# A change to a kernel

A Trainium2 kernel in Tile. Each change is traced through the code before it is run; then its result is given, and at the end why.

## The inputs

From the reference program:

~~~python
D_MODEL = 2048
BATCH = 1
SEQ = 256
DEPTH = 1
DEC_BATCH = 1
DEC_SEQ = 32
PAST_LEN = 512
CHUNK = 64
D_POOL = 1024
POOL_WINDOWS = (2, 4, 8, 16)
N_POOL_GROUPS = 4
POOL_GROUP = D_POOL // N_POOL_GROUPS
POOL_HIST = max(POOL_WINDOWS) - 1
D_SSD = 2048
SSD_HEAD_DIM = 64
SSD_HEADS = D_SSD // SSD_HEAD_DIM
SSD_GROUPS = 2
HEADS_PER_GROUP = SSD_HEADS // SSD_GROUPS
D_STATE = 128
SSD_CONV = 4
CONV_DIM = D_SSD + 2 * SSD_GROUPS * D_STATE
D_MIX = D_POOL + D_SSD
D_IN_PROJ = D_POOL + D_SSD + CONV_DIM + SSD_HEADS
D_FF = 5632
FFN_CONV = 3
EPS = 1e-6
kernel_name = "pool_ssd_hybrid_streaming_step"
_drawn_inputs = setup_inputs
def setup_inputs(seed: int = 0) -> dict:
    key = jax.random.key(seed)
    ks = jax.random.split(key, 32)
    f32 = jnp.float32
    nrm = lambda k, shape, sc: jax.random.normal(k, shape, f32) * sc
    gain = lambda k, shape: 1.0 + 0.1 * jax.random.normal(k, shape, f32)
    dt0 = jnp.exp(jax.random.uniform(ks[10], (DEPTH, SSD_HEADS), f32, np.log(1e-3), np.log(1e-1)))
    return {
        "x_prompt": nrm(ks[0], (BATCH, SEQ, D_MODEL), 1.0),
        "x_sample": nrm(ks[1], (DEC_BATCH, DEC_SEQ, D_MODEL), 1.0),
        "cache_pool": nrm(ks[2], (DEPTH, DEC_BATCH, POOL_HIST, D_POOL), 1.0),
        "state_ssd_conv": nrm(ks[3], (DEPTH, DEC_BATCH, SSD_CONV - 1, CONV_DIM), 1.0),
        "state_ssd": nrm(ks[4], (DEPTH, DEC_BATCH, SSD_HEADS, SSD_HEAD_DIM, D_STATE), 0.1),
        "state_ffn_conv": nrm(ks[5], (DEPTH, DEC_BATCH, FFN_CONV - 1, 2 * D_FF), 1.0),
        "norm_mix_pre": gain(ks[6], (DEPTH, D_MODEL)),
        "w_in": nrm(ks[7], (DEPTH, D_MODEL, D_IN_PROJ), D_MODEL ** -0.5),
        "w_pool": nrm(ks[8], (DEPTH, N_POOL_GROUPS, POOL_GROUP, POOL_GROUP), POOL_GROUP ** -0.5),
        "pool_scale": gain(ks[9], (DEPTH, D_POOL)),
        "ssd_conv_w": nrm(ks[11], (DEPTH, SSD_CONV, CONV_DIM), SSD_CONV ** -0.5),
        "ssd_conv_b": nrm(ks[12], (DEPTH, CONV_DIM), 0.02),
        "ssd_dt_bias": dt0 + jnp.log(-jnp.expm1(-dt0)),
        "ssd_a_log": jnp.log(jax.random.uniform(ks[13], (DEPTH, SSD_HEADS), f32, 1.0, 16.0)),
        "ssd_d": gain(ks[14], (DEPTH, SSD_HEADS)),
        "ssd_norm": gain(ks[15], (DEPTH, D_SSD)),
        "w_out": nrm(ks[16], (DEPTH, D_MIX, D_MODEL), D_MIX ** -0.5),
        "norm_mix_post": gain(ks[17], (DEPTH, D_MODEL)),
        "norm_ffn_pre": gain(ks[18], (DEPTH, D_MODEL)),
        "w_up": nrm(ks[19], (DEPTH, D_MODEL, 2 * D_FF), D_MODEL ** -0.5),
        "ffn_conv_w": nrm(ks[20], (DEPTH, FFN_CONV, 2 * D_FF), FFN_CONV ** -0.5),
        "ffn_conv_b": nrm(ks[21], (DEPTH, 2 * D_FF), 0.02),
        "w_down": nrm(ks[22], (DEPTH, D_FF, D_MODEL), D_FF ** -0.5),
        "norm_ffn_post": gain(ks[23], (DEPTH, D_MODEL)),
    }
def setup_inputs(seed=0):
    import zlib
    import numpy as np
    out = dict(_drawn_inputs(seed))
    spreads = {}
    factors = {'ffn_conv_b': 3.462}
    for name, (base, spread) in spreads.items():
        noise = np.random.default_rng([zlib.crc32(name.encode()), seed]).standard_normal(out[name].shape)
        drawn = base * np.exp(spread * noise) if base else spread * noise
        out[name] = __import__('jax').numpy.asarray(drawn.astype(out[name].dtype))
    for name, factor in factors.items():
        out[name] = (out[name] * factor).astype(out[name].dtype)
    return out
~~~

## The kernel

This version passes the check below. Parts that the changes do not touch are left out, as marked.

~~~python
from contextlib import ExitStack
import concourse.bass as bass
import concourse.tile as tile
from concourse import mybir
from concourse._compat import with_exitstack
from concourse.masks import make_identity
F32 = mybir.dt.float32
F32R = mybir.dt.float32r
AF = mybir.ActivationFunctionType
ALU = mybir.AluOpType
AX = mybir.AxisListType
PSUM = bass.MemoryType.PSUM
DRAM = bass.MemoryType.DRAM
P = 128
TC = {"schedule_with_timeline_sim": True}
D_MODEL = 2048
NP_ = 256
NS = 32
NT = NP_ + NS
D_POOL = 1024
D_SSD = 2048
CONV = 2560
HEADS = 32
D_FF = 5632
EPS = 1e-6
KD = D_MODEL // P
NX = D_SSD // P
NF = D_FF // P
NXC = CONV // P
NU = D_POOL // P
BLK = ((0, P), (P, P), (NP_, NS))
WINDOWS = (2, 4, 8, 16)
HALF = NF // 2
MW = 416
EVAC = 100
FIRST = ((0, 1), (1, 1), (2, 1), (3, 1), (4, 2), (6, 2), (8, 2), (10, 3), (13, 3))
STORES = {3: 0, 9: 4, 15: 10}
BUSY = (7, 5)
PARAMETERS = 6
XS_RATE = (0, 0, 1, 0, 1, 0, 1, 0)
Z_RATE = (1, 0, 1, 1, 0, 1, 1, 0)
TAIL = NT - P
@with_exitstack
def body(
    ctx: ExitStack,
    tc: tile.TileContext,
    x_prompt,
    x_sample,
    cache_pool,
    state_ssd_conv,
    state_ssd,
    state_ffn_conv,
    norm_mix_pre,
    w_in,
    w_pool,
    pool_scale,
    ssd_conv_w,
    ssd_conv_b,
    ssd_dt_bias,
    ssd_a_log,
    ssd_d,
    ssd_norm,
    w_out,
    norm_mix_post,
    norm_ffn_pre,
    w_up,
    ffn_conv_w,
    ffn_conv_b,
    w_down,
    norm_ffn_post,
    y_prompt,
    y_sample,
    new_pool_p,
    new_pool_s,
    new_sconv_p,
# ... lines 76 to 80 left out
):
    nc = tc.nc
    act, dve, pool, pe, sp = nc.scalar, nc.vector, nc.gpsimd, nc.tensor, nc.sync
    def rows(ap):
        return ap.rearrange("o (t p) -> (o t) p", p=P)
    def rows3(ap):
        return ap.rearrange("o r (t p) -> (o r t) p", p=P)
    def rows4(ap):
        return ap.rearrange("o b r (t p) -> (o b r t) p", p=P)
    const = ctx.enter_context(tc.tile_pool(name="const", bufs=1))
    wpool = ctx.enter_context(tc.tile_pool(name="wpool", bufs=4))
    apool = ctx.enter_context(tc.tile_pool(name="apool", bufs=16))
    bpool = ctx.enter_context(tc.tile_pool(name="bpool", bufs=20))
    acc_ps = ctx.enter_context(tc.tile_pool(name="acc_ps", bufs=5, space=PSUM))
    aux_ps = ctx.enter_context(tc.tile_pool(name="aux_ps", bufs=3, space=PSUM))
    dram = ctx.enter_context(tc.tile_pool(name="dram", bufs=1, space=DRAM))
    def aux(shape, name):
        return aux_ps.tile(shape, F32, tag="aux", name=name)
    def atile(name):
        return apool.tile([P, 2, NT], F32R, tag="a", name=name)
    def btile(name):
        return bpool.tile([P, NT], F32, tag="b", name=name)
    def split_from(a, src, scale=None):
        if scale is None:
            act.activation(a[:, 0, :], src, AF.Copy)
            dve.tensor_tensor(a[:, 1, :], src, a[:, 0, :].bitcast(F32), op=ALU.subtract)
        else:
            return (
                act.activation(a[:, 0, :], src, AF.Copy, scale=scale),
                dve.scalar_tensor_tensor(
                    a[:, 1, :], src, scale, a[:, 0, :].bitcast(F32), op0=ALU.mult, op1=ALU.subtract
                ),
            )
    ahead = [0]
    def fetch_w(view, kb, nk, c0, nc_, pin=False):
        raw = wpool.tile([P, nk, nc_], F32, tag="raw", name="raw")
        with tc.high_priority(offset=ahead[0]):
            ins = sp.dma_start(out=raw, in_=view[:, kb : kb + nk, c0 : c0 + nc_])
            if pin:
                tc.keep_in_program_order(ins)
        return raw
    def split_w(raw, kb, nk, nc_, after=(), pin=False):
        out = []
        step = min(nk, 1024 // nc_)
        for k in range(0, nk, step):
            n = min(step, nk - k)
            hi = wpool.tile([P, n, nc_], F32R, tag="hi", name="whi")
            lo = wpool.tile([P, n, nc_], F32R, tag="lo", name="wlo")
            with ExitStack() as order:
                order.enter_context(tc.high_priority(offset=ahead[0]))
                for ins in after:
                    order.enter_context(tc.issue_after(ins.ins))
                parts = (
                    act.activation(hi, raw[:, k : k + n, :], AF.Copy),
                    dve.tensor_tensor(lo, raw[:, k : k + n, :], hi.bitcast(F32), op=ALU.subtract),
                )
                if pin:
                    for ins in parts:
                        tc.keep_in_program_order(ins)
            out.append([(kb + k + i, hi[:, i, :], lo[:, i, :]) for i in range(n)])
        return out
    def split_narrow(raw, kb, nk, nc_, pin):
        pin = tc.keep_in_program_order if pin else lambda ins: ins
        both = xin.tile([P, nk, 2, nc_], F32R, tag="both", bufs=2, name="both")
        pin(act.activation(both[:, :, 0, :], raw, AF.Copy))
        pin(dve.tensor_tensor(both[:, :, 1, :], raw, both[:, :, 0, :].bitcast(F32), op=ALU.subtract))
        return [(kb + k, both[:, k, :, :].rearrange("p r c -> p (r c)")) for k in range(nk)]
    def mm3(out, wh, wl, a, start, stop):
        pe.matmul(out, wh, a[:, 0, :], start=start, stop=False)
        pe.matmul(out, wh, a[:, 1, :], start=False, stop=False)
        pe.matmul(out, wl, a[:, 0, :], start=False, stop=stop)
    def project(view, groups, acts, ksplit, before=None, done=None, spare=(), hold=(), behind=None):
        n_all = sum(-(-w // P) for _, w in groups)
        accs = [acc_ps.tile([P, NT], F32, tag="acc", name="acc") for m in range(n_all - len(spare))]
        accs.extend(spare)
        k_first, k_last = ksplit[0][0], ksplit[-1][0] + ksplit[-1][1] - 1
        after = before(*ksplit[0]) if before else None
        for i, (kb, n) in enumerate(ksplit):
            raws = [fetch_w(view, kb, n, c0, w) for c0, w in groups]
            nxt = None
            if before and i + 1 < len(ksplit):
                nxt = before(*ksplit[i + 1])
            m0 = 0
            for raw, (c0, w) in zip(raws, groups):
                parts = split_w(raw, kb, n, w, ((after or ()) if m0 else ()) + (hold if i else ()))
                for q, part in enumerate(parts):
                    for m in range(w // P):
                        c = slice(m * P, (m + 1) * P)
                        with ExitStack() as order:
                            if behind and part[-1][0] == k_last and m0 + m + 1 == n_all:
                                order.enter_context(tc.issue_after(behind[-1].ins))
                            for k, hi, lo in part:
                                mm3(accs[m0 + m], hi[:, c], lo[:, c], acts[k], k == k_first, k == k_last)
                        if done and i + 1 == len(ksplit) and q + 1 == len(parts):
                            done(m0 + m, accs[m0 + m])
                m0 += w // P
            after = nxt
        return accs
    def blocks_out(d, t, src, pool_):
        s = pool_.tile([P, NT], F32, tag="blocks", bufs=1, name="blocks")
        dve.transpose(s, src)
        dv = d[:, t * P : (t + 1) * P].rearrange("(j r) (i f) -> i r j f", r=32, f=32)
        for i in range(4):
            sp.dma_start(out=dv[i], in_=s[32 * i : 32 * (i + 1), :].rearrange("r (j f) -> r j f", f=32))
    K16 = [(0, 8), (8, 8)]
    ident = const.tile([P, P], F32, name="ident")
    make_identity(nc, ident)
    ones = const.tile([P, P], F32, name="ones")
    pool.memset(ones, 1.0)
    tri = const.tile([P, P], F32, name="tri")
# ... lines 191 to 194 left out
    xin = start.enter_context(tc.tile_pool(name="xin", bufs=1))
    busy = xin.tile([P, NT], F32R, name="busy")
    for o, n in BLK:
        tc.keep_in_program_order(dve.tensor_copy(busy[:, o : o + n], ones[:, 0:n]))
    xs_ = xin.tile([P, D_MODEL], F32, name="xs_")
    tc.keep_in_program_order(dve.memset(xs_[: P - NS, : 2 * P], 0.0))
    eps_t = const.tile([P, 1], F32, name="eps_t")
    pool.memset(eps_t, EPS)
    warm = const.tile([P, 1], F32, name="warm")
    rec = const.tile([P, 16], F32, name="rec")
    for t in range(16):
        pool.memset(rec[:, t : t + 1], 1.0 / (t + 1))
    scan_one = const.tile([HEADS, NT], F32, name="scan_one")
# ... lines 208 to 211 left out
    NE = 4
    ebuf = []
    for i in range(NE):
        e = const.tile([P, 326], F32, name=f"ebuf{i}")
        pool.memset(e, 0.0)
        ebuf.append(e)
    g0_in = xin.tile([KD, P], F32, name="g0_in")
    act.dma_start(out=g0_in, in_=rows(norm_mix_pre))
    pb_in = xin.tile([108, P], F32, name="pb_in")
# ... lines 221 to 224 left out
    xt = xin.tile([P, 2, D_MODEL], F32, name="xt")
    tc.keep_in_program_order(act.dma_start(out=xs_[P - NS :, : 2 * P], in_=x_sample[0][:, : 2 * P]))
    tc.keep_in_program_order(act.activation(warm, eps_t, AF.Copy))
    busy_ps = aux([P, NT], "busy_ps")
    def keep_busy(n):
        for _ in range(n):
            tc.keep_in_program_order(pe.matmul(busy_ps, busy[:, 0:P], busy, start=True, stop=True))
    xpv = x_prompt.rearrange("o (b p) d -> p (o b) d", p=P)
    pa_in = xin.tile([124, P], F32, name="pa_in")
# ... lines 234 to 237 left out
    pc_in = xin.tile([120, P], F32, name="pc_in")
    pool.dma_start(out=pc_in, in_=rows4(cache_pool))
    hp = const.tile([HEADS, 3], F32, name="hp")
    for i, v in enumerate((ssd_dt_bias, ssd_a_log, ssd_d)):
        pool.dma_start(out=hp[:, i : i + 1], in_=v.rearrange("o h -> h o"))
    pf_in = xin.tile([NF * 2, 6, P], F32, name="pf_in")
# ... lines 244 to 248 left out
    def columns(src, n, name):
        o = const.tile([P, n], F32, name=name)
        p_ = aux([P, n], "pt")
        pe.transpose(p_, src, ident[:n, :n])
        dve.tensor_copy(o, p_)
        return o
    keep_busy(BUSY[0])
    g_mix_pre = columns(g0_in, KD, "g0")
    xn = []
    xT = xin.tile([P, KD, NT], F32, name="xT")
    xT_d = dram.tile([P, KD, NT], F32, name="xT_d")
    def input_load(kb, n):
        c = slice(kb * P, (kb + n) * P)
        tc.keep_in_program_order(sp.dma_start(out=xt[:, :, c], in_=xpv[:, :, c]))
    def input_tile(t):
        p_ = aux([P, NT], "pt")
        c = slice(t * P, (t + 1) * P)
        pin = tc.keep_in_program_order if t < 4 else lambda ins: ins
        pin(pe.transpose(p_[:, 0:P], xt[:, 0, c], ident))
        pin(pe.transpose(p_[:, P:NP_], xt[:, 1, c], ident))
        pin(pe.matmul(p_[:, NP_:NT], xs_[:, c], ident[:, P - NS :], start=True, stop=True))
        a = atile("xn")
        xn.append(a)
        def split():
            pin(act.activation(a[:, 0, :], p_, AF.Copy, scale=g_mix_pre[:, t : t + 1]))
            pin(dve.scalar_tensor_tensor(
                a[:, 1, :], p_, g_mix_pre[:, t : t + 1], a[:, 0, :].bitcast(F32), op0=ALU.mult, op1=ALU.subtract
            ))
        def keep():
            pin(dve.tensor_copy(xT[:, t, :], p_))
            if t in STORES:
                c = slice(STORES[t], t + 1)
                act.dma_start(out=xT_d[:, c, :], in_=xT[:, c, :])
        return split, keep
    def parameters():
        pb = columns(pb_in, 108, "pb")
        g_mix_post = pb[:, 60:76]
        g_ffn_pre = pb[:, 76:92]
        g_ffn_post = pb[:, 92:108]
        pa = columns(pa_in, 124, "pa")
        pah = const.tile([P, 100], F32, name="pah")
        act.activation(pah, pa[:, 0:100], AF.Copy, scale=0.5)
        p_scale = pa[:, 100:108]
        g_ssd = const.tile([P, NX], F32, name="g_ssd")
        act.activation(g_ssd, pa[:, 108:124], AF.Copy, scale=0.5)
        pc = columns(pc_in, 120, "pc")
        pf = const.tile([P, 6, NF * 2], F32, name="pf")
        for i in range(0, 6, 3):
            p_ = aux([P, 3, NF * 2], "ptf")
            for j in range(3):
                pe.transpose(p_[:, j, :], pf_in[:, i + j, :], ident[: NF * 2, : NF * 2])
            dve.tensor_copy(pf[:, i : i + 3, :], p_)
        return pb, pah, g_mix_post, g_ffn_pre, g_ffn_post, pa, p_scale, g_ssd, pc, pf
    win = w_in.rearrange("o (k p) c -> p (o k) c", p=P)
    O_Z, O_X = D_POOL, D_POOL + D_SSD
    O_B = O_X + D_SSD
    NB = 512
    first = [acc_ps.tile([P, NT], F32, tag="acc", name="acc") for _ in range(5)]
    raws = {}
    def first_load(i):
        if i < len(FIRST):
            kb, n = FIRST[i]
            input_load(kb, n)
            raws[i] = fetch_w(win, kb, n, O_B, NB + HEADS, pin=True)
    for i in range(3):
        if i == 2:
            c = slice(2 * P, D_MODEL)
            tc.keep_in_program_order(sp.dma_start(out=xs_[P - NS :, c], in_=x_sample[0][:, c]))
        first_load(i)
    def first_tiles(i):
        if i == PARAMETERS:
            prm.extend(parameters())
        return [input_tile(t) for t in range(FIRST[i][0], sum(FIRST[i]))] if i < len(FIRST) else []
    prm = []
    steps = first_tiles(0)
    keep_busy(BUSY[1])
    for i, (kb, n) in enumerate(FIRST):
        first_load(i + 3)
        pin = i < 4
        ahead_steps = first_tiles(i + 1) if i else []
        for split, _ in steps:
            split()
        raw = raws.pop(i)
        parts = split_w(raw[:, :, :NB], kb, n, NB, pin=pin)
        for _, keep in steps:
            keep()
        narrow = split_narrow(raw[:, :, NB:], kb, n, HEADS, pin)
        if not i:
            (_, hi, lo), = parts.pop()
            for w, r in ((hi, 0), (hi, 1), (lo, 0)):
                if w is lo:
                    ahead_steps = first_tiles(1)
                for m in range(4):
                    tc.keep_in_program_order(pe.matmul(
                        first[m], w[:, m * P : (m + 1) * P], xn[0][:, r, :], start=w is hi and not r, stop=False
                    ))
        for part in parts:
            for m in range(4):
                c = slice(m * P, (m + 1) * P)
                for k, hi, lo in part:
                    mm3(first[m], hi[:, c], lo[:, c], xn[k], k == 0, k == KD - 1)
        for k, both in narrow:
            o = first[4][: 2 * HEADS, :]
            pe.matmul(o, both, xn[k][:, 0, :], start=k == 0, stop=False)
            pe.matmul(o, both, xn[k][:, 1, :], start=False, stop=k == KD - 1)
        steps = ahead_steps
    ahead[0] = 200
    sel = const.tile([HEADS, 2], F32, name="sel")
    pick = const.tile([HEADS, NX], F32, name="pick")
    id32 = ident[:HEADS, :HEADS]
    tc.keep_in_program_order(dve.tensor_reduce(sel, id32.rearrange("h (t r) -> h r t", r=2), axis=AX.X, op=ALU.add))
    tc.keep_in_program_order(dve.tensor_reduce(pick, id32.rearrange("h (t r) -> h t r", r=2), axis=AX.X, op=ALU.add))
    sel64 = const.tile([HEADS, 2, 64], F32, name="sel64")
    dve.tensor_copy(sel64, sel.unsqueeze(2).broadcast_to([HEADS, 2, 64]))
    ssum = xin.tile([P, 3], F32, name="ssum")
    pool.memset(ssum, 1.0)
    junk = xin.tile([P, D_MODEL], F32, name="junk")
    for b in range(2):
        act.activation(junk, xt[:, b, :], AF.Square, accum_out=ssum[:, b : b + 1])
    act.activation(junk[P - NS :, :], xs_[P - NS :, :], AF.Square, accum_out=ssum[P - NS :, 2:3])
    rs = xin.tile([P, 3], F32, name="rs")
    act.activation(rs, ssum, AF.Sqrt, bias=eps_t, scale=1.0 / D_MODEL)
    dve.reciprocal(rs, rs)
    p_ = aux([P, NT], "prs")
    for b, (o, n) in enumerate(BLK):
        pe.matmul(p_[:, o : o + n], rs[:, b : b + 1].broadcast_to([P, P]), ident[:, P - n :], start=True, stop=True)
    rstd = const.tile([P, NT], F32, tag="spread", bufs=3, name="rstd")
    dve.tensor_copy(rstd, p_)
    pb, pah, g_mix_post, g_ffn_pre, g_ffn_post, pa, p_scale, g_ssd, pc, pf = prm
    start.close()
    mixer = ExitStack()
    mp = mixer.enter_context(tc.tile_pool(name="mixer", bufs=1))
    sc_stage = const.tile([P, 2, 3, NXC], F32, name="sc_stage")
    np_stage = const.tile([P, 2, 15, NU], F32, name="np_stage")
    hist_c = pb[:, 0:60].rearrange("p (r t) -> p r t", t=NXC)
    hist_u = pc.rearrange("p (r t) -> p r t", t=NU)
    cw = pah[:, 0:80].rearrange("p (r t) -> p r t", t=NXC)
    cb_ = pah[:, 80:100]
    n_conv = [0]
    def conv_in(i, p_):
        e = ebuf[n_conv[0] % NE]
        n_conv[0] += 1
        with tc.high_priority(offset=EVAC):
            dve.tensor_tensor(e[:, 3:259], p_[:, :NP_], rstd[:, :NP_], op=ALU.mult)
            dve.tensor_tensor(e[:, 262:294], p_[:, NP_:], rstd[:, NP_:], op=ALU.mult)
        pool.tensor_copy(e[:, 259:262], hist_c[:, :, i])
        return e
    def conv_out(i, e, out):
# ... lines 397 to 399 left out
        c = mp.tile([P, 291], F32, tag="conv", bufs=2, name="conv")
# ... lines 401 to 405 left out
        th = mp.tile([P, 291], F32, tag="tanh", bufs=2, name="tanh")
# ... lines 407 to 409 left out
    v = mp.tile([HEADS, NT], F32, tag="z", bufs=4, name="v")
    dve.tensor_tensor(v, first[4][:HEADS, :], rstd[:HEADS, :], op=ALU.mult)
    v_lo = mp.tile([HEADS, NT], F32, tag="sq", bufs=2, name="v_lo")
    dve.tensor_tensor(v_lo, first[4][HEADS : 2 * HEADS, :], rstd[HEADS : 2 * HEADS, :], op=ALU.mult)
    dve.tensor_tensor(v, v, v_lo, op=ALU.add)
    bc_in = [conv_in(NX + i, first[i]) for i in range(4)]
    xs_ps = [project(win, [(O_X, 256)], xn, K16)]
    xs_in = {}
    def htile(name, n=NT, tag=None):
        return mp.tile([HEADS, n], F32, tag=tag or name, name=name, bufs={"z": 4}.get(tag, 2) if tag else 1)
# ... lines 420 to 443 left out
    g = mp.tile([HEADS, 4, MW], F32, tag="m", bufs=2, name="g")[:, 0, :]
# ... lines 445 to 453 left out
    g_d = dram.tile([HEADS, MW], F32, name="g_d")
    sp.dma_start(out=g_d, in_=g)
    dec = htile("dec", tag="gsum")
    for (o, n), go, last in zip(BLK, (0, 256, 384), (255, 383, 415)):
        act.activation(dec[:, o : o + n], g[:, go : go + n], AF.Exp, bias=g[:, last : last + 1], scale=-1.0)
    dve.tensor_tensor(dec, dec, dt, op=ALU.mult)
    tok = mp.tile([P, 3, 2, HEADS], F32, name="tok")
    tokd = const.tile([P, 3, HEADS], F32, name="tokd")
    for b, (o, go) in enumerate(((0, 0), (P, 256), (TAIL, MW - P))):
        p_ = aux([P, 3, HEADS], "ptok")
        pe.transpose(p_[:, 0, :], g[:, go : go + P], id32)
        pe.transpose(p_[:, 1, :], dt[:, o : o + P], id32)
# ... lines 466 to 473 left out
    p_ = aux([P, 2 * NX], "phv")
    pe.matmul(p_, sel64.rearrange("h r q -> h (r q)"), hv, start=True, stop=True)
    dcol = const.tile([P, 2 * NX], F32, name="dcol")
    dve.tensor_copy(dcol, p_)
# ... lines 478 to 482 left out
    b_d = dram.tile([NT, 2 * P], F32, name="b_d")
    cbt = mp.tile([P, 2, MW], F32, name="cbt")
    pool.memset(cbt, 0.0)
    for gi in range(2):
        blocks_out(b_d, gi, bc[gi], mp)
        p_ = aux([P, MW], "pcb")
        pe.matmul(p_[:, 0:256], bc[gi][:, 0:P], bc[2 + gi][:, 0:NP_], start=True, stop=True)
        pe.matmul(p_[:, 256:384], bc[gi][:, P:NP_], bc[2 + gi][:, P:NP_], start=True, stop=True)
        pe.matmul(p_[:, 384:], bc[gi][:, TAIL:], bc[2 + gi][:, NP_:], start=True, stop=True)
        dve.tensor_tensor(cbt[:, gi, 0:128], p_[:, 0:128], tri, op=ALU.mult)
        dve.tensor_copy(cbt[:, gi, 128:256], p_[:, 128:256])
# ... lines 494 to 501 left out
    def ssd_first(q):
        gb = mp.tile([P, 4, MW], F32, tag="gb", bufs=2, name="gb")
        sp.dma_start(out=gb, in_=g_d[4 * q : 4 * q + 4, :].unsqueeze(0).broadcast_to([P, 4, MW]))
        h0 = mp.tile([P, 2 * P], F32, tag="h0", bufs=2, name="h0")
        for i in range(4):
            sp.dma_start(
                out=h0[32 * i : 32 * (i + 1), :].rearrange("j (b n) -> j b n", n=32),
                in_=h0r[2 * P * q : 2 * P * (q + 1), 32 * i : 32 * (i + 1)].rearrange("(b j) n -> j b n", j=32),
            )
        h0t = mp.tile([P, 2, P], F32, tag="h0t", bufs=2, name="h0t")
        dve.transpose(h0t.rearrange("p i c -> p (i c)"), h0)
        ce = mp.tile([P, 4, NS], F32, tag="ce", bufs=2, name="ce")
# ... lines 514 to 517 left out
    def ssd_quad(q):
# ... lines 519 to 522 left out
        xk = mp.tile([P, 3, 2 * P], F32, tag="xk", bufs=1, name="xk")
        c = slice(2 * q * P, (2 * q + 2) * P)
        sp.dma_start(out=xk[:, 0:2, :], in_=xs_d[:NP_, c].rearrange("(b p) c -> p b c", p=P))
        sp.dma_start(out=xk[:, 2, :], in_=xs_d[TAIL:, c])
        xw = mp.tile([P, 3, 2 * P], F32, tag="xw", bufs=2, name="xw")
        w = tok[:, :, 1, 4 * q : 4 * q + 4].unsqueeze(3).broadcast_to([P, 3, 4, 64])
# ... lines 529 to 531 left out
        m = mp.tile([P, 4, MW], F32, tag="m", bufs=2, name="m")
        for j in range(4):
            for b, (lo_, hi_) in enumerate(((0, 256), (256, 384), (384, MW))):
                h = 4 * q + j
                act.activation(
# ... lines 537 to 541 left out
        for i in range(2):
            y = aux([P, NT], "py")
            ys.append(y)
            for k in range(4):
                for j in range(2):
                    h = 2 * i + j
                    c = slice(64 * j, 64 * j + 64)
                    f_ = slice(64 * h, 64 * h + 64)
                    if k == 0:
                        ins = pe.matmul(y[c, 0:256], xw[:, 0, f_], m[:, h, 0:256], start=True, stop=False)
                    elif k == 1:
                        ins = pe.matmul(y[c, 128:256], xw[:, 1, f_], m[:, h, 256:384], start=False, stop=True)
                    elif k == 2:
                        ins = pe.matmul(y[c, 256:], xw[:, 2, f_], m[:, h, 384:], start=True, stop=False)
                    else:
                        ins = pe.matmul(y[c, 256:], h0t[:, i, c], ce[:, h, :], start=False, stop=True)
                    if i or k or j:
                        tc.keep_in_program_order(ins)
        if q + 1 < NX // 2:
            ssd_first(q + 1)
        for i in range(2):
            t = 2 * q + i
            dve.scalar_tensor_tensor(xs[t], xs[t], dcol[:, t : t + 1], ys[i], op0=ALU.mult, op1=ALU.add)
    def token_sums(p_, sq, first_, last_, pin=False):
        for b, o in enumerate((0, P, NT - P)):
            ins = pe.matmul(
                p_[:, b : b + 1], sq[:, o : o + P], ones[:, 0:1],
                start=first_ and b == 0, stop=last_ and b == 2, skip_group_check=True,
            )
            if pin:
                tc.keep_in_program_order(ins)
    def token_rstd(p_, scale, name):
        o = const.tile([P, 3], F32, tag="trs", bufs=2, name=name)
        act.activation(o, p_[:, 0:3], AF.Sqrt, bias=eps_t, scale=scale)
        dve.reciprocal(o, o)
        return o
    spread_last = []
    def spread(rs, name, pin=False, out=None):
        p_ = aux([P, NT], name) if out is None else out
        for b, (o, n) in enumerate(BLK):
            ins = pe.matmul(
                p_[:, o : o + n], rs[:, b : b + 1].broadcast_to([P, P]), ident[:, P - n :], start=True, stop=True
            )
            spread_last[:] = [ins]
            if pin:
                tc.keep_in_program_order(ins)
        return p_
    def rstd_all(sq, scale, name):
        p_ = aux([P, 4], "psum_t")
        token_sums(p_, sq, True, True)
        return spread(token_rstd(p_, scale, name), name)
    def copy_out(p_, pool_, name):
        o = pool_.tile([P, NT], F32, tag="spread", bufs=3, name=name)
        act.activation(o, p_, AF.Copy)
        return o
    def sq_add(accum, src, pool_, first_):
        if first_:
            act.activation(accum, src, AF.Square)
        else:
            q = pool_.tile([P, NT], F32, tag="sq", bufs=2, name="sq")
            act.activation(q, src, AF.Square)
            pool.tensor_tensor(accum, accum, q, op=ALU.add)
    gsum = [mp.tile([P, NT], F32, tag="gsum", bufs=2, name="gsum") for _ in range(2)]
    zs = {}
    def gate_in(t, p_):
        z = mp.tile([P, NT], F32, tag="z", bufs=4, name="z")
        with tc.high_priority(offset=EVAC):
            dve.tensor_tensor(z, p_, rstd, op=ALU.mult)
        zs[t] = z
    def gate_silu(t):
        th = mp.tile([P, NT], F32, tag="tanh", bufs=2, name="tanh_z")
        act.activation(th, zs[t], AF.Tanh, scale=0.5)
        dve.scalar_tensor_tensor(zs[t], th, 1.0, zs[t], op0=ALU.add, op1=ALU.mult)
    def gate_mul(t):
        dve.tensor_tensor(xs[t], xs[t], zs[t], op=ALU.mult)
        sq_add(gsum[t // 8], xs[t], mp, t % 8 == 0)
    def xs_evac(i, ps):
        for j in range(2):
            xs_in[2 * i + j] = conv_in(2 * i + j, ps[j])
    def xs_conv(i):
        for j in range(2):
            o = btile("xs")
            conv_out(2 * i + j, xs_in[2 * i + j], o)
            blocks_out(xs_d, 2 * i + j, o, mp)
            xs.append(o)
    xs_d = dram.tile([NT, D_SSD], F32, name="xs_d")
# ... lines 628 to 632 left out
    def run_quads(n):
        for _ in range(n):
            if quads and 2 * quads[0] + 1 < len(xs):
                done[0] = 2 * quads[0] + 1
                ssd_quad(quads.pop(0))
    def run_gates():
        while gates and gates[0] in zs and gates[0] <= done[0]:
            gate_mul(gates.pop(0))
    for i in range(1, NX // 2):
        ps = project(win, [(O_X + 256 * i, 256)], xn, K16)
        xs_evac(i, ps)
        xs_conv(i - 1)
        run_quads(XS_RATE[i])
    for i in range(NX // 2):
        ps = project(win, [(O_Z + 256 * i, 256)], xn, K16)
        for j in range(2):
            gate_in(2 * i + j, ps[j])
# ... lines 650 to 662 left out
    run_gates()
    assert not gates and not quads
    def state_out(stage, n, outs, pool_):
        for s in range(2):
            p_ = aux([n, P], "pso")
            pe.transpose(p_, stage[:, s, :], ident)
            o = pool_.tile([P, P], F32, tag="so", bufs=2, name="so")
            act.activation(o[:n, :], p_, AF.Copy)
            sp.dma_start(out=outs[s], in_=o[:n, :])
    ups = [project(win, [(768, 256)], xn, K16)]
    rg.append(copy_out(rstd_all(gsum[1], 0.25 / 1024, "rg1"), const, "rg1_"))
    mixer.close()
    outp = ExitStack()
    op_ = outp.enter_context(tc.tile_pool(name="outp", bufs=1))
    ubuf = []
    for i in range(4):
        e = op_.tile([P, 350], F32, name=f"ubuf{i}")
# ... lines 680 to 685 left out
    def pool_in(i, p_):
        u = u_of[i] = ubuf[n_u[0] % 4]
        n_u[0] += 1
        with tc.high_priority(offset=EVAC):
            dve.tensor_tensor(u[:, 15:271], p_[:, :NP_], rstd[:, :NP_], op=ALU.mult)
            dve.tensor_tensor(u[:, 286:318], p_[:, NP_:], rstd[:, NP_:], op=ALU.mult)
        pool.tensor_copy(u[:, 271:286], hist_u[:, :, i])
    def pool_tile(i):
# ... lines 694 to 699 left out
        while k < w:
            s = op_.tile([P, 318], F32, tag="win", bufs=3, name="win")
# ... lines 702 to 706 left out
        d = op_.tile([P, NT], F32, tag="dpool", bufs=2, name="dpool")
        dve.scalar_tensor_tensor(d[:, :NP_], cur[:, 15:271], 1.0 / w, u[:, 15:271], op0=ALU.mult, op1=ALU.subtract)
        dve.scalar_tensor_tensor(d[:, NP_:], cur[:, 286:318], 1.0 / w, u[:, 286:318], op0=ALU.mult, op1=ALU.subtract)
        a = op_.tile([P, 2, NT], F32R, tag="du", bufs=4, name="du")
# ... lines 711 to 713 left out
    def pool_group(i):
        raw = fetch_w(wpv, 2 * i, 2, 0, 256)
        wq = split_w(raw, 0, 2, 256)[0]
        for j in range(2):
            o = acc_ps.tile([P, NT], F32, tag="acc", name="acc")
            c = slice(j * P, (j + 1) * P)
            for k, hi, lo in wq:
                mm3(o, hi[:, c], lo[:, c], uin[2 * i + k], k == 0, k == 1)
            a = op_.tile([P, 2, NT], F32R, name=f"mixp{2 * i + j}")
            split_from(a, o, p_scale[:, 2 * i + j : 2 * i + j + 1])
            mix[2 * i + j] = a
    for n, i in enumerate((3, 2, 1, 0)):
        ps = ups.pop() if n == 0 else project(win, [(256 * i, 256)], xn, K16)
        for j in range(2):
            pool_in(2 * i + j, ps[j])
# ... lines 729 to 742 left out
    xT = op_.tile([P, KD, NT], F32, name="xT2")
    x1 = []
    msum = op_.tile([P, NT], F32, name="msum")
    p_m = aux([P, 4], "psum_m")
    tc.keep_in_program_order(act.activation(warm, eps_t, AF.Sqrt))
    last_sq = []
    def mix_out(p_):
        m = len(x1)
        o = btile("mg")
        if m < KD - 2:
            sq_add(msum, p_, op_, m == 0)
        else:
            q = op_.tile([P, NT], F32, name=f"msq{m}")
            with tc.high_priority(offset=400):
                act.activation(q, p_, AF.Square)
            last_sq.append(q)
        if m == KD - 1:
            for i, q in enumerate(last_sq):
                token_sums(p_m, q, False, i == 1, pin=True)
        act.activation(o, p_, AF.Copy, scale=g_mix_post[:, m : m + 1])
        x1.append(o)
    btok = op_.tile([P, 2, 3, P], F32, name="btok")
    for gi in range(2):
        c = slice(gi * P, (gi + 1) * P)
        sp.dma_start(out=btok[:, gi, 0:2, :], in_=b_d[:NP_, c].rearrange("(b p) c -> p b c", p=P))
        pool.memset(btok[: P - NS, gi, 2, :], 0.0)
        sp.dma_start(out=btok[P - NS :, gi, 2, :], in_=b_d[NP_:, c])
    def state_in(t, spare=False):
        if spare:
            xw, a = btile("xw_p"), btile("xw_s")
            xp, xq, h = xw[:, : 2 * P], a[:, :P], a[:, P : 2 * P]
        else:
            a = op_.tile([P, 2, NT], F32R, tag="du", bufs=4, name="xw")
            a = a.rearrange("p r c -> p (r c)").bitcast(F32)
            xp, xq, h = a[:, : 2 * P], a[:, 2 * P : 3 * P], a[:, 3 * P : 4 * P]
        c = slice(t * P, (t + 1) * P)
        w = tokd[:, :, 2 * t : 2 * t + 2]
        pool.dma_start(out=xp.rearrange("p (b c) -> p b c", b=2), in_=xs_d[:NP_, c].rearrange("(b p) c -> p b c", p=P))
        pool.dma_start(out=xq, in_=xs_d[TAIL:, c])
        pool.dma_start(out=h, in_=h0v[:, t, :])
        for x_, w_, n in ((xp, w[:, 0:2, :], 2), (xq, w[:, 2:3, :], 1)) if spare else ((a[:, : 3 * P], w, 3),):
            o = x_.rearrange("p (b r q) -> p b r q", b=n, r=2)
            dve.tensor_tensor(o, o, w_.unsqueeze(3).broadcast_to([P, n, 2, 64]), op=ALU.mult)
        dve.tensor_scalar(h, h, dcol[:, NX + t : NX + t + 1], None, op0=ALU.mult)
        return xp, xq, h
    def state_mm(t, xp, xq, h, pin=False):
        gi = t // 8
        st = acc_ps.tile([P, 2, P], F32, tag="acc", name="pst")
        for o, x_, b in ((0, xp[:, :P], 0), (0, xp[:, P:], 1), (1, xq, 2)):
            ins = pe.matmul(st[:, o, :], x_, btok[:, gi, b, :], start=b != 1, stop=b != 0)
            if pin:
                tc.keep_in_program_order(ins)
        ho = op_.tile([P, 318], F32, tag="win", bufs=3, name="ho")[:, : 2 * P].rearrange("p (r c) -> p r c", r=2)
        act.activation(ho, st, AF.Copy)
        pool.tensor_tensor(ho[:, 1, :], ho[:, 1, :], h, op=ALU.add)
        sp.dma_start(out=hpv[:, t, :], in_=ho[:, 0, :])
        sp.dma_start(out=hsv[:, t, :], in_=ho[:, 1, :])
    LATE = NX - 6
    late_in = []
    def mix_before(g):
        def hook(kb, n):
            if g == 0 and kb == 0:
                pool_group(0)
            if g == 7 and kb == 0:
                token_sums(p_m, msum, True, False)
        return hook
    for grp in ((0, 1), (2,), (3,), (4,), (5,), (6,), (7,)):
# ... lines 810 to 813 left out
        if grp[0] < 6:
            for t in range(LATE * (grp[0] - 2) // 4, LATE * (grp[0] - 1) // 4) if grp[0] else ():
                state_mm(t, *state_in(t))
        elif grp[0] == 6:
            late_in = [state_in(t, t >= LATE + 4) for t in range(LATE, NX)]
        if grp[0] == 0:
            sp.dma_start(out=xT, in_=xT_d)
            state_out(sc_stage.rearrange("p s r t -> p s (r t)"), 60, (rows4(new_sconv_p), rows4(new_sconv_s)), op_)
            state_out(np_stage.rearrange("p s r t -> p s (r t)"), 120, (rows4(new_pool_p), rows4(new_pool_s)), op_)
    rm_t = token_rstd(p_m, 1.0 / D_MODEL, "rm")
    for t in range(LATE, LATE + 2):
        state_mm(t, *late_in[t - LATE], pin=True)
    rm_p = spread(rm_t, "rm", pin=True)
    for t in range(LATE + 2, NX):
        state_mm(t, *late_in[t - LATE], pin=True)
    up_acc = [aux([P, NT], "acc_x") for _ in range(2)]
    hn = []
    late = []
    xsum = op_.tile([P, NT], F32, name="xsum")
    squares = {}
    for s in range(KD + 2):
        if s == 2:
            rm = copy_out(rm_p, const, "rm_")
        if s < KD:
            tc.keep_in_program_order(dve.tensor_tensor(x1[s], x1[s], rm_p if s < 3 else rm, op=ALU.mult))
            tc.keep_in_program_order(dve.tensor_tensor(x1[s], x1[s], xT[:, s, :], op=ALU.add))
        if 0 <= s - 1 < KD:
            t = s - 1
# ... lines 842 to 846 left out
            )
            tc.keep_in_program_order(lo)
            if t == 0:
                late.extend((hi, lo))
            q = xsum if t == 0 else op_.tile([P, NT], F32, tag="sq", bufs=2, name="sq")
            act.activation(q, x1[t], AF.Square)
            squares[t] = q
            hn.append(a)
        if 0 < s - 2:
            tc.keep_in_program_order(dve.tensor_tensor(xsum, xsum, squares.pop(s - 2), op=ALU.add))
    norm_2 = []
    def ffn_rstd():
        if not norm_2:
            p_r = aux([P, NT + 4], "psum_r")
            token_sums(p_r[:, NT:], xsum, True, True)
            with tc.high_priority(offset=800):
                rs = token_rstd(p_r[:, NT:], 1.0 / D_MODEL, "r2")
                norm_2.append(copy_out(spread(rs, "r2", out=p_r[:, :NT]), const, "r2_"))
        return norm_2[0]
    x1d = dram.tile([NT, D_MODEL], F32, name="x1d")
    outp.close()
    ffn = ExitStack()
    fp = ffn.enter_context(tc.tile_pool(name="ffn", bufs=1))
    wuv = w_up.rearrange("o (k p) c -> p (o k) c", p=P)
    wdv = w_down.rearrange("o (k p) c -> p (o k) c", p=P)
    fc_stage = fp.tile([P, 2, 2, 2 * NF], F32, name="fc_stage")
    nconv = [0]
    def fconv(i, p_):
# ... lines 875 to 884 left out
        c = fp.tile([P, 290], F32, tag="fc", bufs=6, name="fc")
# ... lines 886 to 890 left out
    def finish_pair(cg, cv):
        act.activation(cg, cg, AF.Silu)
        fr = fp.tile([P, NT], F32, tag="fr", bufs=2, name="fr")
        dve.tensor_tensor(fr[:, :NP_], cg[:, :NP_], cv[:, :NP_], op=ALU.mult)
        dve.tensor_tensor(fr[:, NP_:], cg[:, 258:], cv[:, 258:], op=ALU.mult)
        a = fp.tile([P, 2, NT], F32R, tag="fa", bufs=23, name="fa")
        split_from(a, fr)
        f.append(a)
    conv_ = {}
    def up(tiles, spare=()):
        each = [(kind, j0 + i) for kind, j0, n in tiles for i in range(n)]
        def out(m, p_):
            kind, j = each[m]
            conv_[kind, j] = fconv(kind * NF + j, p_)
        project(
            wuv, [(kind * D_FF + j * P, n * P) for kind, j, n in tiles], hn,
            [(0, 4), (4, 4), (8, 4), (12, 4)] if spare else K16, done=out, spare=spare,
            hold=tuple(late) if spare else (), behind=spread_last if spare else None,
        )
    def up_half(lo_, hi_):
        for j in range(lo_, hi_, 2):
            if j == 0:
                up(((0, 0, 2), (1, 0, 2), (0, 2, 2), (1, 2, 1)), up_acc)
            else:
                if j != 2:
                    up(((0, j, 2),))
                up(((1, j, 2),) if j != 2 else ((1, 3, 1),))
                for t in range(j - 2, j) if j <= KD else ():
                    blocks_out(x1d, t, x1[t], fp)
            for q in range(j, j + 2):
                finish_pair(conv_.pop((0, q)), conv_.pop((1, q)))
    part = []
    up_half(0, HALF)
    for m in range(0, KD, 2):
        for p_ in project(wdv[:, 0:HALF, :], [(m * P, 256)], f[:HALF], [(0, 8), (8, 8), (16, 6)]):
            o = btile("part")
# ... lines 927 to 929 left out
    for s, o_ in enumerate((new_fconv_p, new_fconv_s)):
# ... lines 931 to 933 left out
        so = fp.tile([2 * NF, 2, P], F32, tag="fso", bufs=1, name="fso")
        act.activation(so, p_, AF.Copy)
        sp.dma_start(out=o_.rearrange("o b r (t p) -> t (o b r) p", p=P), in_=so)
    f2 = f[HALF:]
    fsum = fp.tile([P, NT], F32, tag="fc", bufs=6, name="fsum")
    tc.keep_in_program_order(act.activation(warm, eps_t, AF.Sqrt))
    xr = []
    for q in range(4):
        for b in range(2):
            t = apool.tile([P, 512], F32, tag="a", name="xr")
            sp.dma_start(out=t, in_=x1d[b * P : (b + 1) * P, 512 * q : 512 * (q + 1)])
            xr.append(t)
    xr_s = apool.tile([P, 512], F32, tag="a", name="xr_s")
    for q in range(4):
        sp.dma_start(out=xr_s[NS * q : NS * (q + 1), :], in_=x1d[NP_:NT, 512 * q : 512 * (q + 1)])
    ft = [apool.tile([P, 512], F32, tag="a", name="ft") for _ in range(6)]
    ft += [bpool.tile([P, NT], F32, tag="b", name="ft3") for _ in range(2)]
    ft_s = apool.tile([P, 512], F32, tag="a", name="ft_s")
    p_f = aux([P, 4], "psum_f")
    fd = dram.tile([NT, D_MODEL], F32, name="fd")
    last = {}
    def to_tokens(t):
        if t < KD - 2:
            blocks_out(fd, t, part[t], fp)
            q, n = t // 4, (t % 4 + 1) * P
            if t % 4 == 3 or t == KD - 3:
                c = slice(512 * q, 512 * q + n)
                for b in range(2):
                    sp.dma_start(out=ft[2 * q + b][:, :n], in_=fd[b * P : (b + 1) * P, c])
                sp.dma_start(out=ft_s[NS * q : NS * (q + 1), :n], in_=fd[NP_:NT, c])
            return
        j = t - KD + 2
        if j == 0:
            last.update({b: aux([P, 2 * P], "pft") if b == 2 else acc_ps.tile([P, 2 * P], F32, tag="acc", name="pft") for b in range(3)})
        for b, (o, n) in enumerate(BLK):
            c = slice(j * P, (j + 1) * P)
            if b == 2:
                pe.matmul(last[b][P - NS :, c], part[t][:, o : o + n], ident, start=True, stop=True)
            else:
                pe.transpose(last[b][:, c], part[t][:, o : o + n], ident)
        if j == 1:
            act.activation(ft_s[P - NS :, 2 * P :], last[2][P - NS :, :], AF.Copy)
    def feature_sums(sq, first_, last_):
        for b in range(2):
            pe.matmul(
                p_f[:, b : b + 1], sq[:, b * P : (b + 1) * P], ones[:, 0:1],
                start=first_ and b == 0, stop=False, skip_group_check=True,
            )
        for q in range(4):
            pe.matmul(
                p_f[NS * q : NS * q + NS, 2:3], sq[:, NP_:], ones[:, 0:1],
                start=False, stop=last_ and q == 3, skip_group_check=True,
            )
    def down_out(t, p_):
        dve.tensor_tensor(part[t], part[t], p_, op=ALU.add)
        if t < KD - 2:
            sq_add(fsum, part[t], fp, t == 0)
        else:
            q = fp.tile([P, NT], F32, tag="fr", bufs=2, name="fsq")
            with tc.high_priority(offset=400):
                act.activation(q, part[t], AF.Square)
            feature_sums(q, False, t == KD - 1)
        act.activation(part[t], part[t], AF.Copy, scale=g_ffn_post[:, t : t + 1])
    n_tok = [0]
    for m in range(0, KD, 2):
        def hook(kb, n):
            if m and kb == 16:
                while n_tok[0] < m:
                    to_tokens(n_tok[0])
                    n_tok[0] += 1
            if m == KD - 2 and kb == 16:
                feature_sums(fsum, True, False)
# ... lines 1006 to 1012 left out
    def y_out(q, b):
        x = xr[2 * q + b]
        f_ = ft[2 * q + b]
        for o, n, src in (
            ((0, 512, f_),) if q < 3 else ((0, 2 * P, f_[:, : 2 * P]), (2 * P, 2 * P, last[b]))
        ):
            c = slice(o, o + n)
            dve.scalar_tensor_tensor(x[:, c], src, rf[:, b : b + 1], x[:, c], op0=ALU.mult, op1=ALU.add)
        sp.dma_start(out=y_prompt[0][b * P : (b + 1) * P, 512 * q : 512 * (q + 1)], in_=x)
# ... lines 1022 to 1029 left out
_INS = [
# ... lines 1031 to 1035 left out
_OUTS = [
# ... lines 1037 to 1039 left out
def kernel(**inputs):
# ... lines 1041 to 1045 left out
    for name in _INS:
        a = _np.ascontiguousarray(inputs[name])
        arrays[f"in_{name}"] = a
        args.append(nc.dram_tensor(f"in_{name}", a.shape, mybir.dt.from_np(a.dtype), kind="ExternalInput").ap())
    for i, shape in enumerate(_OUTS):
        args.append(nc.dram_tensor(f"out_{i}", shape, F32, kind="ExternalOutput").ap())
# ... lines 1052 to 1056 left out
~~~

## The check

Each version is built for the chip and then run in the instruction-level simulator with its race detector on. The run must end, and the outputs must be finite and agree with the reference within bounds. A version can fail by a data race, a semaphore race, a deadlock, NaN or inf, wrong values, a read of memory that it has not written, or a refusal by the build. The simulator fills memory that was never written with NaN and refuses most reads of bytes that still belong to an earlier tile. Tile gives a tile its slot at its first write; tiles of one tag take their slots in the order in which the code first writes them, while other ready work may be reordered; a deadlock over slots is found when the kernel is built.

## Change 1, to the kernel above

~~~diff
--- before.py
+++ after.py
@@ -33,10 +33,9 @@
 HALF = NF // 2
 MW = 416
 EVAC = 100
-FIRST = ((0, 1), (1, 1), (2, 1), (3, 1), (4, 2), (6, 2), (8, 2), (10, 3), (13, 3))
+FIRST = ((0, 1), (1, 1), (2, 1), (3, 1), (4, 2), (6, 2), (8, 2), (10, 2), (12, 2), (14, 2))
 STORES = {3: 0, 9: 4, 15: 10}
 BUSY = (7, 5)
-PARAMETERS = 6
 XS_RATE = (0, 0, 1, 0, 1, 0, 1, 0)
 Z_RATE = (1, 0, 1, 1, 0, 1, 1, 0)
 TAIL = NT - P
@@ -141,7 +140,7 @@
         return out
     def split_narrow(raw, kb, nk, nc_, pin):
         pin = tc.keep_in_program_order if pin else lambda ins: ins
-        both = xin.tile([P, nk, 2, nc_], F32R, tag="both", bufs=2, name="both")
+        both = xin.tile([P, nk, 2, nc_], F32R, name="both")
         pin(act.activation(both[:, :, 0, :], raw, AF.Copy))
         pin(dve.tensor_tensor(both[:, :, 1, :], raw, both[:, :, 0, :].bitcast(F32), op=ALU.subtract))
         return [(kb + k, both[:, k, :, :].rearrange("p r c -> p (r c)")) for k in range(nk)]
@@ -304,35 +303,37 @@
     O_B = O_X + D_SSD
     NB = 512
     first = [acc_ps.tile([P, NT], F32, tag="acc", name="acc") for _ in range(5)]
-    raws = {}
-    def first_load(i):
-        if i < len(FIRST):
-            kb, n = FIRST[i]
-            input_load(kb, n)
-            raws[i] = fetch_w(win, kb, n, O_B, NB + HEADS, pin=True)
-    for i in range(3):
-        if i == 2:
+    raws = [wpool.tile([P, 4, NB], F32, tag="raw", name="raw") for _ in range(4)]
+    raw_dt = xin.tile([P, KD, HEADS], F32, name="raw_dt")
+    for i, (kb, n) in enumerate(FIRST):
+        input_load(kb, n)
+        k = slice(kb, kb + n)
+        tc.keep_in_program_order(
+            sp.dma_start(out=raws[kb // 4][:, kb % 4 : kb % 4 + n, :], in_=win[:, k, O_B : O_B + NB])
+        )
+        if i == 1:
             c = slice(2 * P, D_MODEL)
             tc.keep_in_program_order(sp.dma_start(out=xs_[P - NS :, c], in_=x_sample[0][:, c]))
-        first_load(i)
+        if i == 5:
+            tc.keep_in_program_order(sp.dma_start(out=raw_dt, in_=win[:, :, O_B + NB : O_B + NB + HEADS]))
     def first_tiles(i):
-        if i == PARAMETERS:
+        if i + 2 == len(FIRST):
             prm.extend(parameters())
         return [input_tile(t) for t in range(FIRST[i][0], sum(FIRST[i]))] if i < len(FIRST) else []
     prm = []
+    dt_parts = []
     steps = first_tiles(0)
     keep_busy(BUSY[1])
     for i, (kb, n) in enumerate(FIRST):
-        first_load(i + 3)
         pin = i < 4
         ahead_steps = first_tiles(i + 1) if i else []
         for split, _ in steps:
             split()
-        raw = raws.pop(i)
-        parts = split_w(raw[:, :, :NB], kb, n, NB, pin=pin)
+        parts = split_w(raws[kb // 4][:, kb % 4 : kb % 4 + n, :], kb, n, NB, pin=pin)
         for _, keep in steps:
             keep()
-        narrow = split_narrow(raw[:, :, NB:], kb, n, HEADS, pin)
+        narrow = split_narrow(raw_dt, 0, KD, HEADS, False) if i + 3 == len(FIRST) else ()
+        dt_parts.extend(narrow)
         if not i:
             (_, hi, lo), = parts.pop()
             for w, r in ((hi, 0), (hi, 1), (lo, 0)):
@@ -347,7 +348,8 @@
                 c = slice(m * P, (m + 1) * P)
                 for k, hi, lo in part:
                     mm3(first[m], hi[:, c], lo[:, c], xn[k], k == 0, k == KD - 1)
-        for k, both in narrow:
+        while dt_parts and dt_parts[0][0] < len(xn):
+            k, both = dt_parts.pop(0)
             o = first[4][: 2 * HEADS, :]
             pe.matmul(o, both, xn[k][:, 0, :], start=k == 0, stop=False)
             pe.matmul(o, both, xn[k][:, 1, :], start=False, stop=k == KD - 1)
~~~

### Trace

1. Hunks in order.
- `FIRST` goes from nine to ten entries, the tail now (10,2),(12,2),(14,2). `PARAMETERS` is removed.
- `both` in `split_narrow` loses its tag and `bufs=2`.
- `raws` becomes four `[P, 4, NB]` tiles of tag "raw". A new `raw_dt [P, 16, 32]` appears. All loads are issued before the compute loop.
- `parameters()` now runs at `i + 2 == len(FIRST)`.
- The narrow split runs once, at `i + 3 == len(FIRST)`, over all 16 k, into the list `dt_parts`.
- The narrow matmuls into `first[4]` drain `dt_parts` while the head's k is below `len(xn)`.

2. Do the chunks fit the four raw tiles? (0..3,1) go to raws[0] at rows 0..3. (4,2),(6,2) go to raws[1] at 0 and 2, (8,2),(10,2) to raws[2] at 0 and 2, and (12,2),(14,2) to raws[3] at 0 and 2. No chunk crosses a tile, and 4+6+6=16 k are covered. Each `split_w` reads exactly the rows its own DMA wrote. Tag "raw" has the pool's 4 buffers, so the four tiles need no earlier release. Later `project` tiles are `[P, 8, 256]`, also 8192 B, so the slot size is unchanged.

3. Do inputs arrive before use? The `xs_` remainder is issued after i=1, and tile 2 is the first to read columns from 2*P. That read follows in program order, so Tile orders it. `raw_dt` is written whole at i=5 from `O_B + NB`, the same 32 columns the old `raw[:, :, NB:]` held, and it is read only in the compute loop. All these DMAs precede their readers.

4. Space. The pools live together until `start.close()`. wpool: 4×8192 + 4×4096 + 4×4096 = 65536. apool: 16×2304 = 36864. bpool: 20×1152 = 23040. xin: 1152+8192+512+512+16384+512+512+3072+18432+8192, plus 24 for `ssum` and `rs`, is 57496; `both` at 16×2×32×4 = 4096 and `raw_dt` at 2048 make 63640. const, from its printed tiles, is about 18052. The sum is 207132, against about 208 KiB. That leaves over 5,000 bytes, with some lines left out (191-194, 208-211). Nothing printed exceeds the limit.

5. Does `parameters()` run once, before `prm` is unpacked? `first_tiles(8)` is called from trip i=7. `first_tiles(9)` and `first_tiles(10)` miss the condition, and the last returns []. `prm` gets ten entries once. PSUM tag "aux" has 3 slots. At i=7 the tiles of t=10 and 11 are held, and the parameter transposes pass through the third, each released by its copy. Tile 13's `p_` then needs tile 10's slot, which is released by the split and keep of 10. Those depend on neither the later transposes nor the parameter tiles, so no cycle arises here.

6. `STORES` by t: t=3 stores 0..3, t=9 stores 4..9, t=15 stores 10..15. Each is traced in `keep` after its own copy, and earlier tiles were kept before it. The regrouping leaves this intact.

7. First trip. `first_tiles(0)` makes xn[0], and i=0 splits it. `parts.pop()` yields one part with one k (n=1, step=1), so the unpacking holds. `first_tiles(1)` is called inside the loop at `w is lo`. `narrow` is () and `dt_parts` is empty, so `first[4]` gets nothing.

8. Middle trip i=6, chunk (8,2): `ahead_steps = first_tiles(7)` makes xn[10] and xn[11], so `len(xn)` is 12. The splits traced are those of tiles 8 and 9. `i + 3` is 9, not 10, so `dt_parts` is still empty. The main matmuls read xn[8] and xn[9], both written.

9. Trip i=7, chunk (10,2). First `ahead_steps = first_tiles(8)` runs `input_tile(12)` and `input_tile(13)`. In `input_tile` the lines `a = atile("xn")` and `xn.append(a)` run at once, while the writes sit in the closure `split()`. So `len(xn)` is now 14. `for split, _ in steps: split()` covers only tiles 10 and 11. Then `i + 3 == len(FIRST)` holds (10), and `dt_parts` receives k=0..15.

10. Is `dt_parts[0][0] < len(xn)` a test that xn[k] is written? The loop pops k=0 to 13, because 13 < 14. For k=12 and 13 it traces `pe.matmul(o, both, xn[k][:, 0, :], ...)` and the `[:, 1, :]` one. The only writers of xn[12] and xn[13] are the ACT activation and DVE `scalar_tensor_tensor` inside `split()`, called in trip i=8, after these matmuls. Does anything earlier write them? No: the tag "a" has 16 buffers, these are the 13th and 14th tiles of it, and no earlier "a" tile is printed. The reads stand before the first writes in program order, so Tile would at most order the writes after the reads, and can add no dependency that fills the data first.

11. Could the reorder of ready work rescue it? No. A read traced before a write becomes a write-after-read edge, which fixes the bad order. It also comes before the tile's slot is taken by a first write. This happens on every schedule.

12. Last trips: i=8 has `len(xn)` 16 through `first_tiles(9)`, so k=14 and 15 are popped there too, while their splits wait for i=9. The same fault occurs a second time. The start flag at k=0 and the stop at k=15 are otherwise each issued once.

13. Weighing. Raw tile layout, loads, parameters and stores close. The narrow matmuls for k=12..15 read `xn` tiles whose bytes nobody has written. That is certain and comes early. The expected first report is a read of unwritten memory. NaN in dt, or an objection by the build to a tile read before its first write, is the less likely form of the same fault.

Verdict before the run: it reads memory that it has not written, or goes out of bounds (chance of passing: 3 in 100).

### Result

The version read memory that it had not written, or went out of bounds.

~~~text
RuntimeError: Attempt to read data for sbuf tensor xn_476 (id: 65) accessed memory that's uninitialized
~~~

## Trying a fix

Steps 9, 10 and 12 found this: the uninitialized tensor `xn_476` is a tile of `xn`, counted by `len(xn)` before its `split()` is traced. The repair must bound the drain by `kb + n`, the tiles already split; no other printed line tests `len(xn)`.

~~~diff
--- before.py
+++ after.py
@@ -349,5 +349,5 @@
                 for k, hi, lo in part:
                     mm3(first[m], hi[:, c], lo[:, c], xn[k], k == 0, k == KD - 1)
-        while dt_parts and dt_parts[0][0] < len(xn):
+        while dt_parts and dt_parts[0][0] < kb + n:
             k, both = dt_parts.pop(0)
             o = first[4][: 2 * HEADS, :]
~~~

Trip i=7 now drains k=0..11, i=8 drains 12 and 13, and i=9 drains 14 and 15, each after its `split()`. All 16 are issued, with start at k=0 and stop at k=15, so `first[4]` is complete. No tile or byte is added. The main risk is a later fault, such as a race, that the early stop hid, but the printed lines show none. Chance of passing: 88 in 100.

The patched version passed the check.

The run confirms the one changed line; the patched version was not run on a chip. It cures the fault: each narrow matmul now follows the split of its tile. It adds no order beyond that and gives up no part of the change. Another place to mend is `input_tile`: with `xn.append(a)` moved into `split()`, after the two writes, the guard with `len(xn)` would count split tiles. That variant was not run.

## Why change 1 failed

The rule comes from the code and the message: Tile orders a read only after writes traced before it, so a guard must count tiles whose writes are traced, not handles that exist. In the passing kernel, `narrow` held only the chunk's own k, whose splits had been traced in the same trip.

A chip would also compute wrong values: the matmuls would add products of stale SBUF bytes into `first[4]`, which feeds `v` and then, likely, the step sizes (not run).

The trace in hindsight. The verdict was right, and steps 9 and 10 decided it. Step 4's recount agrees: 207132 bytes with over 5,000 left. The failing version reached the simulator, so the build had accepted its space. The message settles step 13's doubt between a build objection and a read of unwritten memory. The patched version passed, so this check found no second fault behind the first.

To carry over. When reads are deferred behind a count of tiles, check that the count covers only tiles whose writes are already traced, not tiles that are merely created and appended ahead of their writing closure.
